# A change to a kernel

A Trainium2 kernel in raw Bass. Each change is traced through the code before it is run; then its result is given, and at the end why.

## The inputs

From the reference program:

~~~python
D_MODEL = 1024
BATCH = 1
SEQ = 1024
DEPTH = 1
PLE_DIM = 256
D_CONF = D_MODEL // 2
D_SC = D_MODEL // 2
N_GROUPS_CONF = 8
N_GROUPS_SC = 8
CONF_KERNEL = 31
SC_KERNEL = 3
FFN_KERNEL = 3
D_FF = 2816
EPS = 1e-6
W_IN_COLS = 2 * D_CONF + 3 * D_SC + 2 * D_MODEL
GRID_W = 64
CTX_LEN = 256
D_MIX = D_MODEL
D_ATTN = D_MIX // 2
D_POOL = D_MIX - D_ATTN
MLA_HEADS = 4
QK_NOPE_DIM = 128
QK_ROPE_DIM = 64
QK_HEAD_DIM = QK_NOPE_DIM + QK_ROPE_DIM
V_HEAD_DIM = D_ATTN // MLA_HEADS
Q_LORA_RANK = 256
KV_LORA_RANK = 128
ROPE_AXIS_DIM = QK_ROPE_DIM // 2
ROPE_BASE = 10000.0
POOL_WINDOWS = (2, 4, 8, 16)
POOL_GROUPS = len(POOL_WINDOWS)
POOL_GROUP_DIM = D_POOL // POOL_GROUPS
Q_BLOCK = 128
NORM_EPS = 1e-6
OFF_CQ = 0
OFF_CKV = OFF_CQ + Q_LORA_RANK
OFF_KR = OFF_CKV + KV_LORA_RANK
OFF_GA = OFF_KR + QK_ROPE_DIM
OFF_PIN = OFF_GA + D_ATTN
OFF_GP = OFF_PIN + D_POOL
D_IN_PROJ = OFF_GP + D_POOL
_drawn_inputs = setup_inputs
def setup_inputs(seed=0):
    out = dict(first_inputs(seed))
    for name, value in second_inputs(seed + 1).items():
        if name != "x":
            out[name + "_2"] = value
    return out
def setup_inputs(seed=0):
    import zlib
    import numpy as np
    out = dict(_drawn_inputs(seed))
    spreads = {}
    factors = {'b_gate': 8.0,
     'conv_a_b': 4.79,
     'ln_a_g': 3.21,
     'ln_a_b': 8.0,
     'conv_f_b': 6.214,
     'g_ple': 7.987,
     'ctx_2': 8.0,
     'c_ctx_2': 8.0,
     'b_mod_2': 5.488,
     'norm_g_2': 3.107,
     'q_lora_g_2': 8.0,
     'w_uq_2': 4.478,
     'kv_lora_g_2': 8.0,
     'q_norm_g_2': 8.0,
     'k_norm_g_2': 8.0,
     'pool_scale_2': 4.412}
    for name, (base, spread) in spreads.items():
        noise = np.random.default_rng([zlib.crc32(name.encode()), seed]).standard_normal(out[name].shape)
        drawn = base * np.exp(spread * noise) if base else spread * noise
        out[name] = __import__('jax').numpy.asarray(drawn.astype(out[name].dtype))
    for name, factor in factors.items():
        out[name] = (out[name] * factor).astype(out[name].dtype)
    return out
~~~

## The kernel

This version passes the check below. Parts that the changes do not touch are left out, as marked.

~~~python
import concourse.bass as bass
from concourse import mybir
from contextlib import ExitStack
F32 = mybir.dt.float32
F32R = mybir.dt.float32r
ALU = mybir.AluOpType
ACT = mybir.ActivationFunctionType
AX = mybir.AxisListType
P = 128
S = 1024
D = 1024
KD = D // P
H = 512
# ... lines 14 to 16 left out
DFF = 2816
NF = DFF // P
NDC = 6
PAIRS = NF - 2
MODG = 3 * D // H
PLE = 256
# ... lines 23 to 27 left out
EPS = 1e-6
# ... lines 29 to 40 left out
COL = {}
# ... lines 42 to 44 left out
        COL[_name] = _at
        _at += _n
SLABS = {}
_at = 0
for _name, _n in (("glu", 2 * KC), ("short", 3 * KC), ("mix_b", 2 * KD), ("mix_a", 2 * KD), ("wo", KD),
                  ("ffn", 4), ("down", 4 * (NDC - 1) + 2), ("w_ple", 2), ("ple", KD), ("mla_in", 4), ("ga", 4),
                  ("pin", 4), ("w_pool", 2), ("pool", 4), ("heads", HEADS), ("out", KD), ("end", 0)):
    SLABS[_name] = _at
    _at += _n
# ... lines 54 to 60 stand in the diff
    _at += _n
class Lin:
    def __init__(self, c, n=0, i=0):
        self.c, self.n, self.i = c, n, i
    def __add__(self, k):
        return Lin(self.c + k, self.n, self.i)
    def val(self, k=0):
        return self.c + k + self.n * self.i if self.n else self.c + k
    def half(self):
        return self.c // 2 + (self.n // 2) * self.i if self.n else self.c // 2
    @property
    def slot(self):
        assert self.n % 2 == 0
        return self.c % 2
# ... lines 75 to 77 left out
def build_program(nc, A, out, ydram, fdram):
    KB4 = 4096
    TB = 4160
    def at(name, shape, dtype, offset):
        return nc.alloc_sbuf_tensor_at(name, shape, dtype, offset=offset)
# ... lines 83 to 85 left out
    o_xah = o_wlo + 2 * KB4
# ... lines 87 to 95 left out
    whi = at("whi", [P, 2, 1024], F32R, o_whi)
    wlo = at("wlo", [P, 2, 1024], F32R, o_wlo)
# ... lines 98 to 101 left out
    R = at("resid", [P, 8, S], F32, o_r)
    ident = at("ident", [P, P], F32, o_c)
    ones = at("ones", [P, P], F32, o_c + 512)
# ... lines 105 to 109 left out
    T = [at(f"t{k}", [P, TB // 4], F32, o_t + k * TB) for k in range(4)]
    rbc = at("rbc", [P, S], F32, o_rbc)
# ... lines 112 to 119 left out
    tcf = at("tok_comb", [P, 4, 4, H], F32, o_xal)
    tch = at("tok_comb_hi", [P, 4, 4, H], F32R, o_xah)
    tcl = at("tok_comb_lo", [P, 4, 4, H], F32R, o_xal)
    wsum = at("w_sums", [P, 4, S], F32, o_xbh)
    wraw = at("w_raw_1", [P, 4, S], F32, o_xbl)
    fraw = [at("f_raw_a", [P, 4, S], F32, o_xal), at("f_raw_b", [P, 4, S], F32, o_xbl + 4 * KB4), at("f_raw_c", [P, 4, S], F32, o_xbl)]
    FSLOT = (0, 1, 2, 0, 1, 0)
    modacc = [at("mod_acc_0", [P, 2, H], F32, o_t + TB), at("mod_acc_1", [P, 2, H], F32, o_t + 2 * TB)]
    xcols = [at("x_columns_0", [P, 4, S], F32, o_xbl + 4 * KB4), at("x_columns_1", [P, 4, S], F32, o_xbh + 4 * KB4)]
    cstage = at("ctx_nat", [P, 2, D], F32, o_xah + 4 * KB4)
    pstage = at("p_nat", [P, 8, PLE], F32, o_xah + 6 * KB4)
    ctxT = at("ctx_t", [P, KD, CTX], F32, o_xal + 6 * KB4)
    hch = at("hc_hi", [P, KD, CTX], F32R, o_xah + 6 * KB4)
    hcl = at("hc_lo", [P, KD, CTX], F32R, o_xal + 6 * KB4)
    S1 = at("sum_sq", [P, S], F32, o_xah)
    S2 = at("sum_sq_g", [P, S], F32, o_xah + KB4)
    Q1 = at("sq", [P, S], F32, o_xal)
    Q2 = at("sq_g", [P, S], F32, o_xal + KB4)
    wpleh = at("w_ple_hi", [P, 2, D], F32R, o_xah + 2 * KB4)
    wplel = at("w_ple_lo", [P, 2, D], F32R, o_xal + 2 * KB4)
    wpoolh = at("w_pool_hi", [P, 4, P], F32R, o_t + 15360)
    wpooll = at("w_pool_lo", [P, 4, P], F32R, o_t + 15360 + 2048)
    ga = at("silu_gate_a", [P, HEADS, S], F32, o_xal)
    cqT = at("cq_t", [P, 2, S], F32, o_xal + 4 * KB4)
    hT = at("h_t", [P, 8, S], F32, o_xbl)
    cosb = at("cosb", [ROPE, S], F32, o_xah)
    sinb = at("sinb", [ROPE, S], F32, o_xah + KB4)
# ... lines 147 to 182 left out
    PS = nc.alloc_psum_tensor("ps", [P, 4096], F32)
    ST, SC, MODB = 2048, 3584, 3072
    sems = {}
    def sem(name):
        if name not in sems:
            sems[name] = nc.alloc_semaphore(name)
        return sems[name]
    def pair(job, a=0, b=1024, p=P):
        return PS[0:p, 1024 * job.slot + a:1024 * job.slot + b]
    def x_pair(job):
        return PS[:, ST + 1024 * job.slot:ST + 1024 * (job.slot + 1)]
    def f32(ap):
        return ap.bitcast(F32)
# ... lines 196 to 204 left out
    pair_free = [sem("pair_free0"), sem("pair_free1")]
    job_done, split_done, slab_begun = sem("job_done"), sem("split_done"), sem("slab_begun")
# ... lines 207 to 215 stand in the diff
        return wsum[:, r, H:S]
    def comb_source(u, n):
        return raw_part(u, {0: 0, 1: 1, 6: 3}[n]) if n in (0, 1, 6) else wsum_part({2: 1, 3: 2, 4: 0, 5: 3}[n])
    def comb_source_ready(engine, q, u, n):
        if n == 0:
            engine.wait_ge(sem(f"st_raw{u % 2}"), q * 128 + 64 * (u // 2 + 1))
# ... lines 222 to 229 stand in the diff
        return slice(H * (n % 2), H * (n % 2 + 1)), n // 2
    def free(job):
        return pair_free[job.slot], job.half() + 1
    def settle(engine):
        engine.wait_ge(sem("consts_in"), 48)
    def sync_program(sp):
        def load(slab, dst_cols, src, first=False):
# ... lines 237 to 242 left out
        def slabk(slab, w, kts, c, n=P, r0=0):
            load(slab, raw[:, slab.slot, 0:kts * n].rearrange("p (k n) -> p k n", n=n),
                 w[ds(r0, kts * P), ds(c, n)].rearrange("(k p) n -> p k n", p=P))
        w_in, w_up, w_down = A["w_in"][0], A["w_up"][0], A["w_down"][0]
        L = Lin(SLABS["glu"])
# ... lines 248 to 268 left out
        def x_columns(u, m):
            to = xcols[u][:, m, :] if isinstance(m, int) else xcols[u][:, ds(m), :].rearrange("p o n -> p (o n)")
# ... lines 271 to 295 left out
        def f_store(src, t):
            sp.wait_ge(sem("f_ready"), t + 1)
# ... lines 298 to 312 stand in the diff
        f_store(T[1], 0)
        sp.wait_ge(job_done, JOBS["ffn"] + 4)
# ... lines 315 to 320 left out
                f_store(T[1], q * 2 + (2 + u))
# ... lines 322 to 346 stand in the diff
            for u in range(2):
                slab8(Lin(SLABS["ple"] + u, 2, q), A["w_ple_gate"][0], q * (2 * P) + u * P)
        w2 = A["w_in_2"][0]
        L = Lin(SLABS["mla_in"])
# ... lines 351 to 353 left out
        sp.dma_start(cosb[:, :], A["rope_cos"]).then_inc(sem("rope_in"), 16)
        sp.dma_start(sinb[:, :], A["rope_sin"]).then_inc(sem("rope_in"), 16)
        L = Lin(SLABS["ga"])
# ... lines 357 to 363 left out
        L = Lin(SLABS["pin"])
# ... lines 365 to 373 left out
        def head_slab(h):
            L = Lin(SLABS["heads"] + h)
            src = raw[:, L.slot, :]
# ... lines 377 to 395 left out
        L = Lin(SLABS["out"])
# ... lines 397 to 410 left out
    def pool_program(pool, n_slabs):
        def split(slab, first=False, lag=0, hi=None, lo=None, n=1024):
            src = raw[:, slab.slot, 0:n]
            if hi is None:
                hi, lo = whi[:, slab.slot, :], wlo[:, slab.slot, :]
            elif len(hi.shape) == 3:
                src = src.rearrange("p (k n) -> p k n", k=hi.shape[1])
            pool.wait_ge(raw_in[slab.slot], (slab.half() + 1) * 16)
            if not first:
                pool.wait_ge(slab_begun, slab.val(-lag))
            nc.gpsimd.tensor_tensor(small[:, 106 + slab.slot:107 + slab.slot], ones[:, 0:1], ones[:, 0:1], ALU.mult)
            nc.gpsimd.tensor_scalar(hi, src, 1.0, 0.0, ALU.mult, ALU.add).then_inc(sem("split_hi"), 1)
            pool.wait_ge(sem("split_hi"), slab.val(1))
            nc.gpsimd.tensor_tensor(lo, src, f32(hi), ALU.subtract).then_inc(split_done, 1)
        pool.wait_ge(sem("consts_set"), 2)
        split(Lin(0), True)
        split(Lin(1), True)
        def comb_split(q, u, n):
            g = 7 * u + n
# ... lines 430 to 450 stand in the diff
                            comb_split(q, u, n)
# ... lines 452 to 464 stand in the diff
                    split(Lin(SLABS["w_ple"] + u), hi=wpleh[:, :, cols], lo=wplel[:, :, cols])
            if begin == SLABS["pool"]:
                pool.wait_ge(sem("krot_done"), 3)
                for u in range(2):
                    split(Lin(SLABS["w_pool"] + u), hi=wpoolh[:, 2 * u:2 * u + 2, :], lo=wpooll[:, 2 * u:2 * u + 2, :], n=2 * P)
# ... lines 470 to 479 left out
                        pool.wait_ge(sem("rs"), 8 * h + t + 1)
# ... lines 481 to 489 left out
    def tensor_program(pe):
        mm = nc.tensor.matmul
        def split_products(dst, whk, wlk, rhk, rlk, first, last, begun=None):
            n = len(dst)
            done = None
            for w, r, f, l in ((whk, rhk, True, False), (whk, rlk, False, False), (wlk, rhk, False, True)):
                for j in range(n):
                    ins = mm(dst[j], w, r[j], start=first and f, stop=last and l)
                    if begun is not None:
                        ins.then_inc(slab_begun, begun)
                        begun = None
                    done = ins
            return done
        def gemm(job, slab, rh, rl, kts, wcol, new_slab=True, n=1024, each_k=None, waited=KD, order=None,
                 col0=0, p=P, begins=1, weights=None, between=None, read=None):
            if job.n or job.c >= 2:
                pe.wait_ge(pair_free[job.slot], job.half())
            if new_slab:
                pe.wait_ge(split_done, slab.val(1))
            cuts = [(a, min(a + H, n)) for a in range(0, n, H)]
            order = order or range(kts)
            for n_k, k in enumerate(order):
                if between is not None:
                    between(n_k)
                if each_k is not None and k < waited:
                    pe.wait_ge(each_k[0], each_k[1] + (k + 1))
                if weights is None:
                    w = slice(wcol(k), wcol(k) + P)
                    wh, wl = whi[0:p, slab.slot, w], wlo[0:p, slab.slot, w]
                else:
                    wh, wl = (x[0:p, wcol(k)[0], wcol(k)[1]] for x in weights)
                last = split_products(
                    [pair(job, a, b) for a, b in cuts], wh, wl,
                    [rh[0:p, k, col0 + a:col0 + b] for a, b in cuts],
                    [rl[0:p, k, col0 + a:col0 + b] for a, b in cuts],
                    k == order[0], k == order[-1], begins if new_slab and k == order[0] else None)
                if read is not None and k == read[0]:
                    last.then_inc(read[1], 1)
            last.then_inc(job_done, 1)
# ... lines 529 to 534 left out
        def transposes(job, srcs):
            if job.n or job.c >= 2:
                pe.wait_ge(pair_free[job.slot], job.half())
            for j, src in enumerate(srcs):
                last = nc.tensor.transpose(pair(job, j * P, j * P + P), src, ident[:, :])
            last.then_inc(job_done, 1)
        def column_sums(src, n, at_col, ready, count):
            pe.wait_ge(ready, count)
            for t in range(n):
                last = mm(PS[:, SC + at_col + t:SC + at_col + t + 1], src[:, t * P:(t + 1) * P],
                          ones[:, 0:1], start=True, stop=True)
            last.then_inc(sem("cols_pe"), 1)
# ... lines 547 to 603 left out
        J, L = Lin(JOBS["mix_b"]), Lin(SLABS["mix_b"])
# ... lines 605 to 617 left out
        J, L = Lin(JOBS["mix_a"]), Lin(SLABS["mix_a"])
# ... lines 619 to 624 left out
        for m in range(KD):
# ... lines 626 to 629 left out
            last.then_inc(sem("xt_pe"), 1)
# ... lines 631 to 648 stand in the diff
            for j in range(4):
                for n in range(2):
                    o = SC + 64 + 2 * j + n
                    last = mm(PS[:, o:o + 1], modacc[g % 2][:, n, j * P:(j + 1) * P], ones[:, 0:1], start=True, stop=True)
            last.then_inc(sem("mod_pe"), 1)
        J, L = Lin(JOBS["ffn"]), Lin(SLABS["ffn"])
        def up_sums(n):
            if n == 6:
                column_sums(rbc, 8, 0, sem("ss_done"), 9)
# ... lines 658 to 660 left out
        gemm(J, L, XBh, XBl, KD, w8, each_k=(sem("fx_lo"), 0), between=up_sums)
        gemm(J + 1, L + 1, XBh, XBl, KD, w8, between=up_scale)
        gemm(J + 2, L + 2, XBh, XBl, KD, w8)
        gemm(J + 3, L + 3, XBh, XBl, KD, w8, read=(3, sem("b12_read")))
        def combination(q, u, n):
            g = 7 * u + n
# ... lines 667 to 674 stand in the diff
                pe.wait_ge(sem("st_copied"), q * 4 + (u + 1))
            else:
                pe.wait_ge(sem("st_read"), q * 40 + (10 * u + (1, 3, 4, 6, 7, 9)[n - 1]))
# ... lines 678 to 683 left out
            for k in range(4):
                w = slice(cols.start + k * P, cols.start + (k + 1) * P)
                for i, (wp, bp) in enumerate(((whi, bh), (whi, bl), (wlo, bh))):
                    last = mm(o, wp[:, s, w], bp[:, k, :], start=k == 0 and i == 0, stop=k == 3 and i == 2)
            last.then_inc(sem("st_done"), 1)
        pe.wait_ge(pair_free[0], (Lin(JOBS["ffn"]) + 4).half())
        with pe.Fori(0, PAIRS // 4) as q:
# ... lines 691 to 723 stand in the diff
                for g in range(MODG):
                    if 8 * g + 7 in mod_rows_at(of // 8, of % 8):
# ... lines 726 to 748 stand in the diff
        for m in range(1, KD):
            gemm(J + 2 * m, L + m, XBh, XBl, KD, w8)
            p_product(J + (2 * m + 1), m)
        def part_sums(src, at_col, final=False):
            for t in range(8):
                last = mm(PS[:, SC + at_col + t:SC + at_col + t + 1], src[:, t * P:(t + 1) * P], ones[:, 0:1], start=True, stop=True)
            if final:
                last.then_inc(sem("cols_pe"), 1)
        J, L = Lin(JOBS["mla_in"]), Lin(SLABS["mla_in"])
# ... lines 758 to 761 left out
        gemm(J, L, hch, hcl, KD, w8, n=CTX)
# ... lines 763 to 805 left out
        j, L = Lin(JOBS["ga"]), Lin(SLABS["ga"])
        gemm(j, L, XBh, XBl, KD, w8, between=key_sums)
# ... lines 808 to 815 left out
        J, L = Lin(JOBS["pin"]), Lin(SLABS["pin"])
        for gq in range(4):
            gemm(J + gq, L + gq, XBh, XBl, KD, w8, begins=3 if gq == 2 else 1)
        J, L = Lin(JOBS["pool"]), Lin(SLABS["pool"])
# ... lines 820 to 852 left out
        def query_product(h, c, col, at_bank, sums=None):
# ... lines 854 to 879 left out
        def scores(g, a, k0, k1, sums=None):
# ... lines 881 to 1015 left out
        J, L = Lin(JOBS["out"]), Lin(SLABS["out"])
# ... lines 1017 to 1028 left out
    def one(f):
        return f[0], 1
    cqs = at("sq_cq", [P, 2, S], F32, o_xah + 4 * KB4)
    var, sd, rcp = small[:, 0:16], small[:, 16:32], small[:, 32:48]
    ssq, c_ss = small[:, 48:56], small[:, 56:58]
# ... lines 1034 to 1037 left out
    tmp8, tmp8b = small[:, 110:118], small[:, 118:126]
# ... lines 1039 to 1041 left out
    def scalar_program(act):
        fn = nc.scalar.activation
        def root(n, count):
            act.wait_ge(sem("var"), count)
            fn(sd[:, 0:n], var[:, 0:n], ACT.Sqrt).then_inc(sem("sd"), 1)
# ... lines 1047 to 1054 left out
            act.wait_ge(sem("row_var"), t + 1)
            fn(sd[:, t:t + 1], var[:, t:t + 1], ACT.Sqrt).then_inc(sem("row_sd"), 1)
# ... lines 1057 to 1149 left out
                act.wait_ge(sem("ss_done"), q * 2 + (u + 1))
                fn(T[3][:, 0:S], tile(R, m), ACT.Square).then_inc(sem("fx_sq"), 1)
# ... lines 1152 to 1161 left out
        act.wait_ge(sem("cols_pe"), 2)
# ... lines 1163 to 1167 left out
            act.wait_ge(sem("tc_dve"), subs)
            fn(tch[:, j, :, :], tcf[:, j, :, :], ACT.Copy).then_inc(sem("tc_act"), 1)
# ... lines 1170 to 1174 left out
        def weight_hi(q, g):
            u, n = g // 7, g % 7
            cols, s = ring(g % 4)
            comb_source_ready(act, q, u, n)
            act.wait_ge(sem("st_done"), q * 28 + (g + 1))
            fn(whi[:, s, cols], comb_source(u, n), ACT.Copy).then_inc(sem("st_hi"), 1)
        act.wait_ge(slab_begun, SLABS["ffn"] + 4)
# ... lines 1182 to 1185 left out
        act.wait_ge(job_done, JOBS["ffn"] + 4)
# ... lines 1187 to 1193 stand in the diff
            g = 7 * u
            act.wait_ge(sem("st_done"), q * 28 + (4 + 7 * u + 1))
            act.wait_ge(sem("st_read"), q * 40 + (10 * u + 9))
            fn(T[3][:, 0:H], PS[:, 0:H], ACT.Copy).then_inc(sem("st_copied"), 1)
# ... lines 1198 to 1206 left out
            act.wait_ge(sem("st_read"), q * 40 + (10 + 10 * u + 8))
            act.wait_ge(sem("f_out"), t * 16)
# ... lines 1209 to 1211 left out
        with act.Fori(0, PAIRS // 4 - 1) as q:
            for u in range(4):
# ... lines 1214 to 1242 stand in the diff
                    if t == 0:
                        act.wait_ge(sem("st_read"), 10 * PAIRS + 10)
                    else:
                        act.wait_ge(sem("c_sq"), 1)
# ... lines 1247 to 1254 stand in the diff
                    fn(ctxT[:, :, t * P:(t + 1) * P], pair(J).rearrange("p (m n) -> p m n", n=P), ACT.Copy).then_inc(*one(free(J)))
                for k in range(2):
# ... lines 1257 to 1270 stand in the diff
        act.wait_ge(sem("gx_ready"), 1)
        for m in range(8):
            fn(ctxT[:, m, :], ctxT[:, m, :], ACT.Identity, scale=Gc[:, m:m + 1], bias=mod_sb[:, m, 1:2]).then_inc(sem("hc_f"), 1)
        act.wait_ge(sem("hc_f"), 8)
        fn(hch[:, :, :], ctxT[:, :, :], ACT.Copy).then_inc(sem("hc_f"), 1)
        with act.Fori(0, KD - 1) as m:
            act.wait_ge(*free(Lin(JOBS["ple"], 2, m)))
            fn(T[1][:, 0:S], T[0][:, 0:S], ACT.Sigmoid).then_inc(sem("pg_sig"), 1)
# ... lines 1279 to 1281 left out
            fn(Q1[:, :], tile(R, m), ACT.Square).then_inc(sem("q12"), 1)
            fn(Q2[:, :], tile(R, m), ACT.Square, scale=dcol("g_final", m)).then_inc(sem("q12"), 1)
# ... lines 1284 to 1288 left out
        J = Lin(JOBS["mla_in"])
# ... lines 1290 to 1343 left out
                act.wait_ge(sem("cols_pe"), 6)
# ... lines 1345 to 1432 left out
    def vector_program(dve):
        tt, ts, stt = nc.vector.tensor_tensor, nc.vector.tensor_scalar, nc.vector.scalar_tensor_tensor
        marks = [0]
        steps = [0]
        def link(ins):
            steps[0] += 1
            ins.then_inc(sem("chain"), 1)
            dve.wait_ge(sem("chain"), steps[0])
# ... lines 1441 to 1444 left out
        def rstd(n, width, cols, count, roots, dg=None, dcount=None, at_col=0, to=None, src=None):
            dve.wait_ge(sem("cols_pe"), cols)
            ts(var[:, 0:n], PS[:, SC + at_col:SC + at_col + n] if src is None else src, 1.0 / width, EPS, ALU.mult, ALU.add).then_inc(sem("var"), 1)
            dve.wait_ge(sem("sd"), count)
            to = rcp[:, 0:n] if to is None else to
            link(nc.vector.reciprocal(to, sd[:, 0:n]))
            if dg is not None:
                diagonals(dg, n, to)
# ... lines 1453 to 1459 left out
            ts(var[:, t:t + 1], ssq[:, t:t + 1], 1.0 / D, EPS, ALU.mult, ALU.add).then_inc(sem("row_var"), 1)
        def x_rcp(t):
            dve.wait_ge(sem("row_sd"), t + 1)
# ... lines 1463 to 1485 left out
        after_all(sem("mod_mac"), 1)
# ... lines 1487 to 1495 left out
        def read_mod(g):
            dve.wait_ge(sem("mod_pe"), g + 1)
            if isinstance(g, int):
                to, bias = mod_sb[:, 4 * g:4 * g + 4, :], tab[:, COL["b_mod_2"] + 4 * g:COL["b_mod_2"] + 4 * g + 4]
            else:
                to, bias = mod_sb[:, ds(g * 4, 4), :], tab[:, ds(g * 4 + COL["b_mod_2"], 4)]
            tt(to, PS[:, SC + 64:SC + 72].rearrange("p (t n) -> p t n", n=2),
               bias.unsqueeze(2).to_broadcast([P, 4, 2]), ALU.add).then_inc(sem("mod_read"), 1)
# ... lines 1504 to 1506 left out
                ts(acc, w, cs[:, 0, n:n + 1], None, ALU.mult).then_inc(sem("mod_mac"), 1)
            else:
                dve.wait_ge(sem("mod_mac"), macs + (2 * k + n - 1))
                stt(acc, w, cs[:, k, n:n + 1], acc, ALU.mult, ALU.add).then_inc(sem("mod_mac"), 1)
# ... lines 1511 to 1617 left out
        after_all(sem("ss_done"), 1)
# ... lines 1619 to 1622 left out
            tt(rbc[:, :], rbc[:, :], T[3][:, 0:S], ALU.add).then_inc(sem("ss_done"), 1)
# ... lines 1624 to 1633 left out
                dve.wait_ge(sem("ss_done"), q * 2 + (u + 2))
# ... lines 1635 to 1638 left out
            dve.wait_ge(sem("tc_act"), ready)
            if n:
                dve.wait_ge(sem("tc_dve"), n)
            tt(tcf[:, to, :, :], tcf[:, a, :, :], tcf[:, b, :, :], ALU.subtract).then_inc(sem("tc_dve"), 1)
# ... lines 1643 to 1647 left out
                dve.wait_ge(sem("f_out"), t * 16)
            ts(T[1][:, 0:S], T[0][:, 0:S], dcol("conv_f_w", t), dcol("conv_f_b", t), ALU.mult, ALU.add).then_inc(sem("fc_tap"), 1)
        def taps(t):
            for w in range(1, TAPS_F):
                dve.wait_ge(sem("fc_tap"), t * 3 + w)
                stt(T[1][:, 0:S], T[0][:, w:w + S], dcol("conv_f_w", t + NF * w), T[1][:, 0:S],
                    ALU.mult, ALU.add).then_inc(sem("fc_tap"), 1)
# ... lines 1655 to 1664 left out
        def first_product(t):
            dve.wait_ge(sem("gelu"), t + 1)
            tt(T[1][:, 0:S], T[1][:, 0:S], T[2][:, 0:S], ALU.mult).then_inc(sem("f_ready"), 1)
        def weight_sums(q, u):
# ... lines 1669 to 1676 left out
            tt(s2, s1, a11, ALU.subtract).then_inc(sem("st_sum"), 1)
# ... lines 1678 to 1683 stand in the diff
            n = [0]
            def product(k):
                dve.wait_ge(sem("st_done"), q * 28 + (4 + 7 * u + k + 1))
                return PS[:, H * k:H * (k + 1)]
            def step(ins):
                ins.then_inc(sem("st_read"), 1)
            def after(k):
                dve.wait_ge(sem("st_read"), q * 40 + (10 + 10 * u + k))
            kept, summed = T[3][:, first], T[3][:, second]
            P2 = product(1)
            dve.wait_ge(sem("st_copied"), q * 4 + (u + 2))
# ... lines 1695 to 1701 left out
            if following is not None:
                weight_sums(*following)
            P5 = product(4)
            after(4)
# ... lines 1706 to 1724 stand in the diff
        def token_low(j):
            dve.wait_ge(sem("tc_act"), 17 + j)
            tt(tcl[:, j, :, :], tcf[:, j, :, :], f32(tch[:, j, :, :]), ALU.subtract).then_inc(sem("tc_dve"), 1)
        after_all(sem("st_read"), 10)
        after_all(sem("st_copied"), 1)
        after_all(sem("st_done"), 4)
        first_gate(0)
        first_tap(0)
# ... lines 1733 to 1740 stand in the diff
        token_low(3)
        first_tap(1)
        taps(1)
        first_up(1)
        first_product(1)
        with dve.Fori(0, PAIRS // 4 - 1) as q:
            for u in range(4):
                comb_pair(q, u, (q, u + 1))
# ... lines 1749 to 1760 stand in the diff
            tt(R[:, m, :], pair(J), R[:, m, :], ALU.add).then_inc(*one(free(J)))
# ... lines 1762 to 1767 stand in the diff
                    tt(XAl[:, 4 + k, :], pair(J), f32(XAh[:, 4 + k, :]), ALU.subtract).then_inc(*one(free(J)))
            for m in range(8):
                down(c, m)
                if mod_rows_at(c, m):
                    for r in mod_rows_at(c, m):
                        g, k = r // 8, r % 8
                        if r == 0:
                            dve.wait_ge(sem("f_out"), 16 * NF)
                        if k == 4 and g:
                            read_mod(g - 1)
                        dve.wait_ge(sem(f"modw_in{r % 4}"), 16 * (r // 4 + 1))
                        for n in range(2):
# ... lines 1780 to 1795 stand in the diff
        link(ts(tmp8b, mod_sb[:, 8:16, 1], 1.0, None, ALU.add))
        tt(Gc, tmp8b, ngc, ALU.mult).then_inc(sem("gx_ready"), 1)
        link(ts(tmp8, mod_sb[:, 8:16, 0], 1.0, None, ALU.add))
# ... lines 1799 to 1828 left out
        dve.wait_ge(sem("cols_pe"), 4)
# ... lines 1830 to 1833 left out
        stt(var[:, 8:16], tot[:, 0, :], EPS / D, tot[:, 1, :], ALU.mult, ALU.add).then_inc(sem("var"), 1)
        dve.wait_ge(sem("sd"), 4)
# ... lines 1836 to 1852 left out
        dve.wait_ge(sem("cols_pe"), 5)
        link(nc.vector.tensor_copy(krc, PS[:, SC + 32:SC + 32 + KT]))
        rstd(KT, 128, 5, 5, 4, dgck[:, :, :])
        J = Lin(JOBS["mla_in"])
# ... lines 1857 to 1934 left out
            nc.vector.reciprocal(rsum4[:, t % 4:t % 4 + 1], rsum4[:, t % 4:t % 4 + 1]).then_inc(sem("rs"), 1)
# ... lines 1936 to 2064 left out
    for half in (0, 32):
# ... lines 2066 to 2083 left out
    arrays, A = {}, {}
# ... lines 2085 to 2087 left out
        A[name] = nc.dram_tensor(f"in_{name}", a.shape, mybir.dt.from_np(a.dtype), kind="ExternalInput").ap()
    out = nc.dram_tensor("out_x", (1, S, D), F32, kind="ExternalOutput").ap()
    ydram = nc.dram_tensor("y_scratch", (8, P, S), F32, kind="Internal").ap()
    fdram = nc.dram_tensor("f_scratch", (NF, P, S), F32, kind="Internal").ap()
# ... lines 2092 to 2094 left out
~~~

## The check

Each version is built for the chip and then run in the instruction-level simulator with its race detector on. The run must end, and the outputs must be finite and agree with the reference within bounds. A version can fail by a data race, a semaphore race, a deadlock, NaN or inf, wrong values, a read of memory that it has not written, or a refusal by the build. The simulator fills memory that was never written with NaN and refuses most reads of bytes that still belong to an earlier tile.

## Change 1, to the kernel above

~~~diff
--- before.py
+++ after.py
@@ -54,7 +54,7 @@
 JOBS = {}
 _at = 0
 for _name, _n in (("x", 8), ("glu", 2 * KC), ("short", 3 * KC), ("mix_b", 2 * KD), ("mix_a", 2 * KD), ("wo", KD),
-                  ("ffn", 4), ("down0", 8), ("ctx", 2), ("p", 2), ("down", 8 * (NDC - 2)), ("ffn_end", 8),
+                  ("ffn", 4), ("down0", 16), ("ctx", 2), ("p", 2), ("down", 8 * (NDC - 3)), ("ffn_end", 8),
                   ("ple", 2 * KD), ("mla_in", 6), ("ga", 4), ("pin", 4), ("pool", 8), ("heads", 0),
                   ("out", KD), ("end", 0)):
     JOBS[_name] = _at
@@ -207,9 +207,13 @@
     def f_parts(c):
         return ((XAh[:, 0:4, :], XAl[:, 0:4, :]), (XBh[:, 4:8, :], XBl[:, 4:8, :]), (XBh[:, 0:4, :], XBl[:, 0:4, :]))[FSLOT[c]]
     def f_tiles(c):
-        return 4 if c < NDC - 1 else 2
+        return 4 if c else 2
+    def f_base(c):
+        return 4 * c - 2 if c else 0
     def down_job(c):
-        return Lin(JOBS["down0"]) if c == 0 else Lin(JOBS["ffn_end"]) if c == NDC - 1 else Lin(JOBS["down"] + 8 * (c - 1))
+        return Lin(JOBS["down0"] + 8 * c) if c < 2 else Lin(JOBS["ffn_end"]) if c == NDC - 1 else Lin(JOBS["down"] + 8 * (c - 2))
+    def down_slab_at(c):
+        return Lin(SLABS["down"] + f_base(c))
     def raw_part(u, r):
         return raw[:, r // 2, H * (r % 2):H * (r % 2 + 1)] if u % 2 == 0 else wraw[:, r, H:S]
     def wsum_part(r):
@@ -222,8 +226,8 @@
         elif n in (2, 3, 5):
             engine.wait_ge(sem("st_sum"), q * 16 + (4 * u + {2: 2, 3: 3, 5: 4}[n]))
     def mod_rows_at(c, m):
-        j = 8 * c + m - 2
-        return range(min(48, (7 * j + 4) // 5), min(48, (7 * (j + 1) + 4) // 5)) if j >= 0 else range(0)
+        j = 8 * c + m - 8
+        return range(min(48, (3 * j + 1) // 2), min(48, (3 * j + 4) // 2)) if j >= 0 else range(0)
     def mod_row_buffer(r):
         return T[3 * (r % 2)][:, H * (r // 2 % 2):H * (r // 2 % 2 + 1)]
     def ring(n):
@@ -298,15 +302,16 @@
             to = fdram[t] if isinstance(t, int) else fdram[ds(t, 1)].rearrange("o p n -> (o p) n")
             sp.dma_start(to, src[:, 0:S]).then_inc(sem("f_out"), 16)
         def f_load(c):
+            a = f_base(c)
             for u in range(f_tiles(c) // 2):
-                sp.dma_start(fraw[FSLOT[c]][:, 2 * u:2 * u + 2, :], fdram[4 * c + 2 * u:4 * c + 2 * u + 2].rearrange("t p n -> p t n")
+                sp.dma_start(fraw[FSLOT[c]][:, 2 * u:2 * u + 2, :], fdram[a + 2 * u:a + 2 * u + 2].rearrange("t p n -> p t n")
                              ).then_inc(sem(f"load_in{2 * (c % 2) + u}"), 16)
         def down_slab(c, k):
-            L = Lin(SLABS["down"] + 4 * c + k)
-            if c < NDC - 1:
-                slabk(L, w_down, 4, k * 2 * P, 2 * P, c * 4 * P)
+            L = down_slab_at(c) + k
+            if c:
+                slabk(L, w_down, 4, k * 2 * P, 2 * P, f_base(c) * P)
             else:
-                slabk(L, w_down, 2, k * H, H, c * 4 * P)
+                slabk(L, w_down, 2, k * H, H)
         up_slabs(Lin(SLABS["ffn"]), 0)
         sp.wait_ge(split_done, SLABS["ffn"] + 4)
         comb_raw(0, 0, 2 * P)
@@ -322,25 +327,41 @@
         sp.wait_ge(sem("st_split"), 7 * (PAIRS - 1))
         down_slab(0, 0)
         down_slab(0, 1)
+        sp.wait_ge(sem("f_out"), 16 * (NF - 2))
+        sp.wait_ge(sem("st_done"), 4 + 7 * PAIRS - 4)
+        f_load(0)
         f_store(T[1], NF - 2)
-        sp.wait_ge(sem("f_out"), 16 * (NF - 1))
-        sp.wait_ge(sem("st_done"), 4 + 7 * PAIRS - 3)
-        f_load(0)
+        sp.wait_ge(sem("st_done"), 4 + 7 * PAIRS - 1)
+        f_load(1)
         sp.wait_ge(sem("st_done"), 4 + 7 * PAIRS)
         sp.dma_start(cstage[:, :, :], A["ctx_2"][0].rearrange("(t p) f -> p t f", p=P)).then_inc(sem("ctx_p_in"), 16)
         sp.dma_start(pstage[:, :, :], A["p"][0, 0].rearrange("(t p) f -> p t f", p=P)).then_inc(sem("ctx_p_in"), 16)
-        f_load(1)
-        down_slab(0, 2)
         f_store(T[1], NF - 1)
-        down_slab(0, 3)
-        f_load(2)
-        for n in range(4, 4 * (NDC - 1) + 2):
-            down_slab(n // 4, n % 4)
-            if n in (7, 11, 19):
-                sp.wait_ge(job_done, down_job({7: 0, 11: 1, 19: 3}[n]).val(8))
-                if n == 19:
+        def mod_rows(rs):
+            for r in rs:
+                if r == 0:
+                    sp.wait_ge(sem("st_read"), 10 * PAIRS + 10)
+                    sp.wait_ge(sem("f_ready"), NF)
+                if r >= 4:
+                    sp.wait_ge(sem("mod_mac"), 2 * r - 5)
+                sp.dma_start(mod_row_buffer(r), A["w_mod_2"][0][(r % 8) * P:(r % 8 + 1) * P, (r // 8) * H:(r // 8 + 1) * H]
+                             ).then_inc(sem(f"modw_in{r % 4}"), 16)
+        mod_rows(range(0, 4))
+        issued = [4]
+        def rows_until(j):
+            to = mod_rows_at(j // 8, j % 8).stop + 1
+            mod_rows(range(issued[0], min(48, to)))
+            issued[0] = max(issued[0], to)
+        for n in range(2, 4 * (NDC - 1) + 2):
+            c, k = (n + 2) // 4, (n + 2) % 4
+            down_slab(c, k)
+            if n in (3, 5, 9, 17):
+                if n > 3:
+                    sp.wait_ge(job_done, down_job({5: 0, 9: 1, 17: 3}[n]).val(8))
+                if n == 17:
                     sp.wait_ge(sem("f_out"), 16 * NF)
-                f_load({7: 3, 11: 4, 19: 5}[n])
+                f_load({3: 2, 5: 3, 9: 4, 17: 5}[n])
+            rows_until(2 * n + 1)
         for u in range(2):
             slabk(Lin(SLABS["w_ple"] + u), A["w_ple"][0], 2, u * H, H)
         with sp.Fori(0, KD // 2) as q:
@@ -430,21 +451,15 @@
             cols, s = ring(g % 4)
             pool.wait_ge(sem("st_hi"), q * 28 + (g + 1))
             nc.gpsimd.tensor_tensor(wlo[:, s, cols], comb_source(u, n), f32(whi[:, s, cols]), ALU.subtract).then_inc(sem("st_split"), 1)
-        def comb_token_lo(n):
-            pool.wait_ge(sem("tc_act"), 17 + n)
-            pool.wait_ge(sem("tc_dve"), 4)
-            nc.gpsimd.tensor_tensor(tcl[:, n, :, :], tcf[:, n, :, :], f32(tch[:, n, :, :]), ALU.subtract).then_inc(sem("tc_pool"), 1)
         def f_low(c):
             hi, lo = f_parts(c)
-            for k in (0, 3) if c == 0 else range(f_tiles(c)):
-                pool.wait_ge(sem("f_hi"), 4 * c + k + 1)
+            for k in (2, 3) if c == 1 else range(4):
+                pool.wait_ge(sem("f_hi"), f_base(c) + k + 1)
                 nc.gpsimd.tensor_tensor(lo[:, k, :], fraw[FSLOT[c]][:, k, :], f32(hi[:, k, :]), ALU.subtract).then_inc(sem("f_lo"), 1)
         for begin, end, lag in ((2, SLABS["ffn"] + 4, 0), (SLABS["ple"], SLABS["w_pool"], 0),
                                 (SLABS["pool"], SLABS["heads"], 0),
                                 (SLABS["out"] + 2, n_slabs, 0)):
             if begin == SLABS["ple"]:
-                comb_token_lo(0)
-                comb_token_lo(1)
                 with pool.Fori(0, PAIRS // 4) as q:
                     for u in range(4):
                         for n in range(7):
@@ -452,13 +467,14 @@
                 L = Lin(SLABS["down"])
                 pool.wait_ge(sem("st_done"), 4 + 7 * PAIRS - 2)
                 split(L)
-                f_low(0)
                 pool.wait_ge(sem("st_done"), 4 + 7 * PAIRS)
                 split(L + 1)
-                for c in range(NDC):
-                    for k in range(2 if c in (0, NDC - 1) else 4):
-                        split(L + (4 * c + k + (2 if c == 0 else 0)))
-                        if k == (2 if c == NDC - 2 else 1) and c < NDC - 1:
+                for c in range(1, NDC):
+                    for k in range(4):
+                        split(down_slab_at(c) + k)
+                        if (c, k) == (1, 0):
+                            f_low(1)
+                        if k == 1 and c < NDC - 1:
                             f_low(c + 1)
                 for u in range(2):
                     cols = slice(u * H, u * H + H)
@@ -631,18 +647,19 @@
             if m == 0:
                 warm(3)
             gemm(Lin(JOBS["wo"] + m), Lin(SLABS["wo"] + m), XAh, XAl, KD, w8, each_k=(sem("mx_lo"), 0) if m == 0 else None)
-        def ffn_down(c, begins=1, sums=None, between=None):
-            J, L = down_job(c), Lin(SLABS["down"] + 4 * c)
+        def ffn_down(c, between=None):
+            J, L = down_job(c), down_slab_at(c)
             hi, lo = f_parts(c)
             kts = f_tiles(c)
             per = 8 // kts
+            def first_lows(k):
+                pe.wait_ge(*((sem("tc_dve"), 11 + k) if k < 2 else (sem("f_lo"), k - 1)))
             for m in range(KD):
-                if sums is not None and m >= 3:
-                    sums(m - 3)
                 if between is not None:
                     between(m)
                 gemm(J + m, L + m // per, hi, lo, kts, lambda k: k * (P * per) + (m % per) * P, new_slab=m % per == 0,
-                     begins=begins if m == 0 else 1, each_k=(sem("f_lo"), 4 * c - 2) if m == 0 else None)
+                     begins=3 if (c, m) == (NDC - 1, 4) else 1, between=first_lows if (c, m) == (1, 0) else None,
+                     each_k=None if m or c == 1 else (sem("f_lo"), f_base(c) - 4) if c else (sem("tc_dve"), 8))
         def mod_columns(g, macs):
             settle(pe)
             pe.wait_ge(sem("mod_mac"), macs)
@@ -667,8 +684,7 @@
             cols, s = ring(g % 4)
             o = PS[:, H * n:H * (n + 1)]
             if n in (2, 3, 4, 6) and u == 0:
-                ready = {2: ("tc_pool", 1), 3: ("tc_pool", 2), 4: ("tc_dve", 5), 6: ("tc_dve", 6)}[n]
-                pe.wait_ge(sem(ready[0]), ready[1])
+                pe.wait_ge(sem("tc_dve"), {2: 5, 3: 6, 4: 7, 6: 8}[n])
                 if n == 2:
                     pe.wait_ge(pair_free[1], (Lin(JOBS["ffn"]) + 5).half())
             if n == 0:
@@ -691,33 +707,6 @@
             for u in range(4):
                 for n in range(7):
                     combination(q, u, n)
-        J, L = Lin(JOBS["down0"]), Lin(SLABS["down"])
-        pe.wait_ge(pair_free[0], J.half())
-        pe.wait_ge(pair_free[1], J.half())
-        pe.wait_ge(split_done, L.val(1))
-        hi, lo = f_parts(0)
-        pe.wait_ge(sem("st_copied"), PAIRS + 1)
-        pe.wait_ge(sem("st_read"), 10 * PAIRS + 4)
-        for k in range(4):
-            if k in (0, 3):
-                pe.wait_ge(sem("f_lo"), k // 3 + 1)
-            else:
-                pe.wait_ge(sem("tc_dve"), k + 6)
-            for m in range(2):
-                w = slice(k * 2 * P + m * P, k * 2 * P + m * P + P)
-                last = split_products([pair(J + m, 0, H), pair(J + m, H, S)], whi[:, 0, w], wlo[:, 0, w],
-                                      [hi[:, k, 0:H], hi[:, k, H:S]], [lo[:, k, 0:H], lo[:, k, H:S]], k == 0, k == 3,
-                                      1 if k == 0 and m == 0 else None)
-                if k == 3:
-                    last.then_inc(job_done, 1)
-        for m in range(2, KD):
-            gemm(J + m, L + m // 2, hi, lo, 4, lambda k: k * 2 * P + (m % 2) * P, new_slab=m % 2 == 0)
-        for t in range(2):
-            pe.wait_ge(sem("cs_ready"), t + 1)
-            transposes(Lin(JOBS["ctx"] + t), [cstage[:, t, k * P:(k + 1) * P] for k in range(KD)])
-        for k in range(2):
-            pe.wait_ge(sem("ctx_p_in"), 32)
-            transposes(Lin(JOBS["p"] + k), [pstage[:, t, k * P:(k + 1) * P] for t in range(8)])
         def columns_due(c):
             def hook(m):
                 of = 8 * c + m - 3
@@ -726,23 +715,29 @@
                         pe.wait_ge(sem("mod_read"), g + 1)
                         mod_columns(g, 16 * (g + 1) + 1)
             return hook
-        for c in range(1, NDC - 1):
+        J, L = Lin(JOBS["down0"]), Lin(SLABS["down"])
+        pe.wait_ge(pair_free[0], J.half())
+        pe.wait_ge(pair_free[1], J.half())
+        pe.wait_ge(split_done, L.val(1))
+        pe.wait_ge(sem("st_copied"), PAIRS + 1)
+        pe.wait_ge(sem("st_read"), 10 * PAIRS + 4)
+        ffn_down(0)
+        ffn_down(1, columns_due(1))
+        for t in range(2):
+            pe.wait_ge(sem("cs_ready"), t + 1)
+            transposes(Lin(JOBS["ctx"] + t), [cstage[:, t, k * P:(k + 1) * P] for k in range(KD)])
+        for k in range(2):
+            pe.wait_ge(sem("ctx_p_in"), 32)
+            transposes(Lin(JOBS["p"] + k), [pstage[:, t, k * P:(k + 1) * P] for t in range(8)])
+        for c in range(2, NDC):
             ffn_down(c, between=columns_due(c))
-        def square_sums(m):
-            pe.wait_ge(sem("fx_sq"), 9 + m)
-            for t in range(8):
-                last = mm(PS[:, SC + 128 + 8 * m + t:SC + 129 + 8 * m + t], T[1 + 2 * (m % 2)][:, t * P:(t + 1) * P],
-                          ones[:, 0:1], start=True, stop=True)
-            last.then_inc(sem("cols_pe") if m == KD - 1 else sem("ss_done"), 1)
         def end_sums(n):
-            if n in (2, 4):
-                square_sums(n // 2 + 5)
-        ffn_down(NDC - 1, 3, square_sums)
+            if n == 4:
+                column_sums(rbc, 8, 128, sem("ss_done"), 16)
         def p_product(J, m):
             gemm(J, None, XAh[:, 4:6, :], XAl[:, 4:6, :], 2, lambda k: (k, slice(m * P, m * P + P)), new_slab=False,
                  weights=(wpleh, wplel))
         J, L = Lin(JOBS["ple"]), Lin(SLABS["ple"])
-        square_sums(5)
         gemm(J, L, XBh, XBl, KD, w8, each_k=(sem("fx_lo"), 8), between=end_sums)
         broadcast(T[0][:, 0:1024].rearrange("p (t n) -> p t n", n=P), 8, 3)
         p_product(J + 1, 0)
@@ -1187,7 +1182,7 @@
         weight_hi(0, 3)
         def f_hi(c, ks):
             for k in ks:
-                act.wait_ge(sem(f"load_in{2 * (c % 2) + k // 2}"), (0 if c % 2 else 96) + 16 * (c // 2 + 1))
+                act.wait_ge(sem(f"load_in{2 * (c % 2) + k // 2}"), (0 if c % 2 else 96) + 16 * (c // 2 + (0 if c % 2 == 0 and k >= 2 else 1)))
                 fn(f_parts(c)[0][:, k, :], fraw[FSLOT[c]][:, k, :], ACT.Copy).then_inc(sem("f_hi"), 1)
         def comb_out(q, u, final=False):
             t = q * 4 + (u + 2)
@@ -1214,29 +1209,11 @@
                 comb_out(q, u)
         for u in range(4):
             comb_out(PAIRS // 4 - 1, u, u == 3)
-        f_hi(0, (2, 3))
+        f_hi(1, range(4))
         gelu(NF - 1)
-        def mod_rows(rs):
-            for r in rs:
-                if r == 0:
-                    act.wait_ge(sem("st_read"), 10 * PAIRS + 10)
-                    act.wait_ge(sem("f_ready"), NF)
-                if r >= 4:
-                    act.wait_ge(sem("mod_mac"), 2 * r - 5)
-                act.dma_start(mod_row_buffer(r), A["w_mod_2"][0][(r % 8) * P:(r % 8 + 1) * P, (r // 8) * H:(r // 8 + 1) * H]
-                              ).then_inc(sem(f"modw_in{r % 4}"), 16)
-        f_hi(1, range(4))
-        mod_rows(range(0, 4))
-        f_hi(2, range(4))
-        issued = [4]
-        def rows_until(c, m):
-            to = min(48, mod_rows_at(c, m).stop + 2)
-            mod_rows(range(issued[0], to))
-            issued[0] = max(issued[0], to)
         for c in range(NDC):
-            if c >= 3:
-                rows_until(*{3: (1, 1), 4: (3, 0), 5: (4, 1)}[c])
-                f_hi(c, range(f_tiles(c)))
+            if c >= 2:
+                f_hi(c, range(4))
             if c == 0:
                 for t in range(2):
                     act.wait_ge(sem("ctx_p_in"), 32)
@@ -1247,8 +1224,7 @@
                     fn(rbc[:, :], cstage[:, t, :], ACT.Square, accum_out=c_ss[:, t:t + 1]).then_inc(sem("c_sq"), 1)
                 act.wait_ge(sem("row_var"), 9)
                 fn(sd[:, 8:10], var[:, 8:10], ACT.Sqrt).then_inc(sem("row_sd"), 1)
-            if c == 1:
-                rows_until(0, 7)
+            if c == 2:
                 for t in range(2):
                     J = Lin(JOBS["ctx"] + t)
                     act.wait_ge(job_done, J.val(1))
@@ -1257,14 +1233,14 @@
                     J = Lin(JOBS["p"] + k)
                     act.wait_ge(job_done, J.val(1))
                     fn(XAh[:, 4 + k, :], pair(J), ACT.Copy).then_inc(sem("pt_hi"), 1)
-        rows_until(4, 7)
         for m in range(KD):
             act.wait_ge(*free(Lin(JOBS["ffn_end"] + m)))
             fn(XBh[:, m, :], R[:, m, :], ACT.Copy, scale=col("g_ple", m)).then_inc(sem("fx_hi"), 1)
-            act.wait_ge(sem("mod_pe"), MODG)
-            if m >= 2:
-                act.wait_ge(sem("ss_done"), m + 8)
-            fn(T[1 + 2 * (m % 2)][:, 0:S], R[:, m, :], ACT.Square).then_inc(sem("fx_sq"), 1)
+            act.wait_ge(sem("mod_pe"), MODG - 1)
+            act.wait_ge(sem("mod_mac"), 16 * MODG + 1)
+            if m >= 3:
+                act.wait_ge(sem("ss_done"), m + 7)
+            fn(T[1 + 2 * (m % 2)][:, 0:S] if m else rbc[:, :], R[:, m, :], ACT.Square).then_inc(sem("fx_sq"), 1)
         root(8, 3)
         act.wait_ge(sem("bc_pe"), 3)
         fn(rbc[:, :], PS[:, ST:ST + S], ACT.Copy).then_inc(sem("rbc_ready"), 1)
@@ -1678,6 +1654,10 @@
             tt(s3, a11, a21, ALU.subtract).then_inc(sem("st_sum"), 1)
             dve.wait_ge(sem("st_sum"), q * 16 + (i4 + 2))
             tt(s4, a12, s2, ALU.subtract).then_inc(sem("st_sum"), 1)
+        def f_low(c, k):
+            hi, lo = f_parts(c)
+            dve.wait_ge(sem("f_hi"), f_base(c) + k + 1)
+            tt(lo[:, k, :], fraw[FSLOT[c]][:, k, :], f32(hi[:, k, :]), ALU.subtract).then_inc(sem("tc_dve"), 1)
         def comb_pair(q, u, following):
             t = q * 4 + (u + 2)
             first, second = slice(0, H), slice(H, S)
@@ -1706,19 +1686,22 @@
             dve.wait_ge(sem("f_ready"), t)
             step(tt(T[2][:, second], P5, kept, ALU.add))
             step(tt(summed, P5, summed, ALU.add))
+            if following is None:
+                f_low(0, 0)
             P3 = product(5)
             after(6)
             step(tt(T[0][:, 2 + H:2 + S], P3, summed, ALU.add))
             after(7)
             step(tt(T[0][:, 2 + H:2 + S], T[0][:, 2 + H:2 + S], rbc[:, second], ALU.mult))
+            if following is None:
+                f_low(0, 1)
             step(tt(T[2][:, first], product(6), kept, ALU.add))
             after(9)
             step(tt(T[2][:, 0:S], T[2][:, 0:S], rbc[:, :], ALU.mult))
+            taps(t)
             if following is None:
-                for k in (1, 2):
-                    dve.wait_ge(sem("f_hi"), k + 1)
-                    tt(f_parts(0)[1][:, k, :], fraw[FSLOT[0]][:, k, :], f32(f_parts(0)[0][:, k, :]), ALU.subtract).then_inc(sem("tc_dve"), 1)
-            taps(t)
+                f_low(1, 0)
+                f_low(1, 1)
             after(10)
             dve.wait_ge(sem("gelu"), t + 1)
             tt(T[1][:, 0:S], T[1][:, 0:S], T[2][:, 0:S], ALU.mult).then_inc(sem("f_ready"), 1)
@@ -1733,8 +1716,10 @@
         taps(0)
         first_up(0)
         token_comb(3)
+        token_low(0)
+        token_low(1)
+        first_product(0)
         token_low(2)
-        first_product(0)
         first_gate(1)
         dve.wait_ge(sem("b12_read"), 1)
         weight_sums(0, 0)
@@ -1749,12 +1734,6 @@
         q = PAIRS // 4 - 1
         for u in range(4):
             comb_pair(q, u, (q, u + 1) if u < 3 else None)
-        dve.wait_ge(sem("c_sq"), 2)
-        ts(var[:, 8:10], c_ss[:, 0:2], 1.0 / D, EPS, ALU.mult, ALU.add).then_inc(sem("row_var"), 1)
-        dve.wait_ge(sem("row_sd"), 9)
-        link(nc.vector.reciprocal(rcp[:, 8:10], sd[:, 8:10]))
-        for t in range(2):
-            ts(cstage[:, t, :], cstage[:, t, :], rcp[:, 8 + t:9 + t], None, ALU.mult).then_inc(sem("cs_ready"), 1)
         def down(c, m):
             J = down_job(c) + m
             dve.wait_ge(job_done, J.val(1))
@@ -1762,6 +1741,13 @@
         dve.wait_ge(sem("cs"), 2)
         for c in range(NDC - 1):
             if c == 1:
+                dve.wait_ge(sem("c_sq"), 2)
+                ts(var[:, 8:10], c_ss[:, 0:2], 1.0 / D, EPS, ALU.mult, ALU.add).then_inc(sem("row_var"), 1)
+                dve.wait_ge(sem("row_sd"), 9)
+                link(nc.vector.reciprocal(rcp[:, 8:10], sd[:, 8:10]))
+                for t in range(2):
+                    ts(cstage[:, t, :], cstage[:, t, :], rcp[:, 8 + t:9 + t], None, ALU.mult).then_inc(sem("cs_ready"), 1)
+            if c == 2:
                 for k in range(2):
                     J = Lin(JOBS["p"] + k)
                     dve.wait_ge(sem("pt_hi"), k + 1)
@@ -1780,16 +1766,17 @@
                             mod_mac(k, n, mod_row_buffer(r), 16 * g + 1, g % 2)
         for m in range(KD + 1):
             if m < KD:
-                J = Lin(JOBS["ffn_end"] + m)
-                dve.wait_ge(job_done, J.val(1))
-                tt(R[:, m, :], pair(J), R[:, m, :], ALU.add).then_inc(*one(free(J)))
+                down(NDC - 1, m)
+            if m == 3:
+                read_mod(MODG - 1)
             if m >= 1:
                 dve.wait_ge(sem("fx_hi"), 8 + m)
                 stt(XBl[:, m - 1, :], R[:, m - 1, :], col("g_ple", m - 1), f32(XBh[:, m - 1, :]), ALU.mult, ALU.subtract).then_inc(sem("fx_lo"), 1)
-        dve.wait_ge(sem("cols_pe"), 3)
-        link(nc.vector.tensor_reduce(tmp8, PS[:, SC + 128:SC + 192].rearrange("p (m t) -> p t m", t=8), AX.X, ALU.add))
-        rstd(8, D, 3, 3, 3, T[0][:, 0:1024].rearrange("p (t n) -> p t n", n=P), src=tmp8)
-        read_mod(MODG - 1)
+            if m >= 2:
+                dve.wait_ge(sem("fx_sq"), 8 + m)
+                dve.wait_ge(sem("ss_done"), m + 7)
+                tt(rbc[:, :], rbc[:, :], T[1 + 2 * ((m - 1) % 2)][:, 0:S], ALU.add).then_inc(sem("ss_done"), 1)
+        rstd(8, D, 3, 3, 3, T[0][:, 0:1024].rearrange("p (t n) -> p t n", n=P), at_col=128)
         dve.wait_ge(sem("mod_read"), 7)
         gfc = tab[:, COL["g_final"]:COL["g_final"] + 8]
         ngc = tab[:, COL["norm_g_2"]:COL["norm_g_2"] + 8]
~~~

### Trace

1. Hunks in order.
- `JOBS`: down0 8→16, down 32→24; with ffn_end's 8 the total stays 48.
- Helpers: `f_tiles`, `f_base`, `down_job`, `down_slab_at`, `mod_rows_at`. The two-tile chunk moves from c=5 to c=0.
- SP: `f_load`, `down_slab`, earlier `f_load(0)` and `f_load(1)`, and the modulation-row DMAs, moved here from ACT.
- Pool: token lows removed, `f_low` and the slab split loop rearranged.
- PE `ffn_down`: new waits, and `begins=3` at (5,4). The combination now waits on `tc_dve`.
- PE: the handwritten down0 is replaced by `ffn_down(0)`. ctx/p transposes move after chunk 1. `square_sums` becomes one `column_sums(rbc, ...)`.
- ACT: `load_in` counts, `f_hi` order, squares into rbc/T[3]/T[1].
- DVE: `f_low`, token lows 0 and 1, cs block moved, running sum in rbc, `read_mod(5)` at m=3.

2. Chunk arithmetic. NF=22, NDC=6. Bases are 0,2,6,10,14,18 and tile counts 2,4,4,4,4,4, so 22 tiles. Slabs: chunk 0 has 2 of [2 k-tiles x 512], the others 4 of [4 x 256], so 22, matching `4*(NDC-1)+2`. The SP loop gives n=2 → (1,0), n=9 → (2,3), n=21 → (5,3). Consistent.

3. Do the load counts meet? Chunk 0 issues only u=0, so `load_in0` reaches 112 and `load_in1` stays at 96. Chunk 2 waits 128 on `load_in0` and, for k>=2, 112 on `load_in1`. Chunk 4 waits 144 and 128. Odd chunks wait 16, 32, 48. All agree. Can `f_load(2)` help meet the wait of chunk 0? SP first passes `f_ready >= 22`, which follows DVE `f_low(0,1)`, which follows `f_hi >= 2`; ordered.

4. Are the early loads safe? `f_load(0)` fills XAl tiles 0,1, the bytes of `tcl[:,0]`, after `st_done` 140 of 144. The outstanding products are n=3..6. By the ready table, n=2 waits for the first token low; the exact operand line is left out. `f_load(1)` writes XBl[4:8] after 143, with only n=6 outstanding; that product waits for token low 3 and takes its weights from `wraw[:,3]` in the first half of XBl. No conflict in the printed lines.

5. `tc_dve` tally: four combinations give 4, token lows 0..3 give 5..8, matching {2:5,3:6,4:7,6:8}. `f_low(0,0)`, `(0,1)`, `(1,0)`, `(1,1)` give 9..12. `ffn_down(0)` waits 8+k+1 = 9,10, and `first_lows` waits 11,12, then `f_lo` 1,2. Chunk 2 waits `f_lo` 2+k+1 = 3..6, and Pool delivers two for chunk 1, then four. Correct. DVE waits `f_hi >= 1` before its seventh `st_read` step. If ACT's first chunk-0 highs stood after its `st_read ... +8` wait, a cycle would result; their lines are left out, so the verdict cannot rest there.

6. Modulation rows: index j=8c+m-8 yields rows 0,1; 2; 3,4; and so on, with row 47 at j=31, which is (4,7). Row r>=4 waits `mod_mac >= 2r-5`, exactly both macs of row r-4. Group 1 ends at j=10, PE takes it at j=13, and DVE's `read_mod(1)` at row 20 is also j=13, after `down`. PE does the columns before that gemm, so no cycle. At SP n=6, row 9 waits for row 5 at absolute index 11, which needs slab 3, already loaded. At n=19, row 47 waits for row 43 at index 36, slab 16, also loaded.

7. SP/Pool cycle through `f_load(5)`? It is issued after slab 17 loads. The load's own wait is left out; reuse of its raw slot needs the split of slab 15. Pool splits (4,1), slab 15, and only then enters `f_low(5)`. `down_job(3)` finishing needs slabs up to 13. No cycle.

8. Final sums: `ss_done` starts at 9, and tile j's add brings it to j+9, so 16 at j=7, which `column_sums` waits for. ACT's m=3 overwrites T[3] after count 10, tile 1's add. T[1] was `modacc_0`, whose last reader is group 4, covered by `mod_pe >= 5`. T[3] as row buffer is covered by `mod_mac >= 97`. Closed.

9. What is the effect of moving the four-tile chunk to c=5? `FSLOT[5]=0`, so `f_parts(5)` is XAh[:,0:4] and XAl[:,0:4], and `f_tiles(5)=4` makes every gemm m=0..7 read tiles 0,1,2,3. Formerly it read only tiles 0,1.

10. Who else uses tiles 2 and 3? `wpleh = at("w_ple_hi", [P, 2, D], F32R, o_xah + 2 * KB4)` covers 8192..16383 from o_xah, precisely tiles 2 and 3 at 4096 bytes each. `wplel` covers the same tiles of XAl. Both are written by Pool in `split(Lin(SLABS["w_ple"] + u), hi=wpleh..., lo=wplel...)`.

11. Does a wait hold that split until chunk 5 ends? Let D be `SLABS["down"]`; w_ple slabs are D+22 and D+23. The split waits for `raw_in` and `slab_begun >= slab.val(0)`, hence D+22 and D+23. In chunk 5, (5,0) brings the count to D+19 and (5,2) to D+20. At (5,4), `begins=3` fires on the first matmul of slab D+20, giving D+23. Both w_ple waits pass there, as does slab D+21's wait. Pool's order is split D+21, then w_ple 0 and 1; the printed loop has no further wait.

12. Could `raw_in` cover it? w_ple 0 goes into the raw slot of slab D+20, whose split precedes (5,4); w_ple 1 follows split D+21. SP's last row wait concerns row 43, index 36, before chunk 5. None involves the end of (5,4)..(5,7). PE meanwhile reads `hi[:,2]`, `hi[:,3]` and their lows in (5,4) at k=2,3 and again in (5,5), (5,6), (5,7). Pool's write of `wpleh[:, :, 0:512]` overlaps `hi[:,2:4,0:512]`. The Trainium skill's architecture page says engines run in parallel and synchronise only through semaphores, so nothing orders them.

13. Weighing: the write-after-read conflict on XAh/XAl tiles 2,3 is unordered by every printed wait, independent of left-out lines. The raced weights would also corrupt the last down products, but the detector meets the unordered accesses first. The forecast is a data race between Pool's w_ple split and PE's chunk-5 reads.

Verdict before the run: it fails with a data race (chance of passing: 6 in 100).

### Result

The version failed with a data race.

~~~text
RaceCondition: Single-core race (core 0)
WRITE(w_ple_hi_98) without proper synchronization with prior op READ(xa_hi_52) which is PE instruction #5581, but this WRITE is only synchronized with PE instructions through #5565.
Prior Instruction I-6547 :  PE Matmult out=[dt.float32@ps_set:[[4096, 128], [1, 512]]] in=[dt.float32r@xa_hi_52_set+2048:[[8192, 128], [1, 512]], dt.float32r@wlo_51_set+512:[[2048, 128], [1, 128]]] start_tensor_calc=False stop_tensor_calc=False tile_size=(128, 128) tile_position=(0, 0) 
Current Instruction I-1184 :  PL TensorScalarPtr out=[dt.float32r@w_ple_hi_98_set:[[2048, 128], [1024, 2], [1, 512]]] in=[dt.float32@raw_49_set:[[2048, 128], [1, 1024]], 1, 0] op0=AluOpType.mult reverse0=False op1=AluOpType.add reverse1=False apply_transpose=False is_tensor_scalar_addr=False is_scalar_tensor_tensor=False is_tensor_tensor_scan=False negate_second_output=False  update:S[split_hi]++1
~~~

## Trying a fix

Steps 9 to 13 found it: `f_tiles(5)=4` set it off. PE #5565 is the `begins=3` matmul at (5,4); #5581, sixteen later, reads XAh tile 2 while I-1184 writes `w_ple_hi`. Only PE's completion of job (5,7) covers all readers, so Pool must wait for that before splitting.

~~~diff
--- before.py
+++ after.py
@@ -477,4 +477,5 @@
                         if k == 1 and c < NDC - 1:
                             f_low(c + 1)
+                pool.wait_ge(job_done, down_job(NDC - 1).val(8))
                 for u in range(2):
                     cols = slice(u * H, u * H + H)
~~~

`down_job(5).val(8)` equals `JOBS["ple"]`, the count after the eighth chunk-5 job, so every read of tiles 2 and 3, high and low, precedes both splits. Pool has already split slab D+21 and finished `f_low(5)`, so PE can reach the count without Pool; the loads of the later slabs merely queue. The increments come from PE in order, so later ones are safe. The remaining risk is a second fault in the reordered final sums or in left-out lines. Chance of passing: 87 in 100.

The patched version passed the check.

The pass confirms that, in the simulator, the new `job_done` wait orders both w_ple splits after chunk 5; the patched version was not run on a chip. The patch cures the fault. It gives up Pool's overlap with (5,4) to (5,7) for those splits. The first ple split, queued behind them, could pass its own `slab_begun` wait at (5,6), so it gives up its overlap with (5,6) and (5,7). That later loads "merely queue" leans on the left-out wait in `load`. The change's other hunks were not tested alone.

## Why change 1 failed

The rule is that a write onto aliased bytes must be ordered after their last read. A `slab_begun` increment on a gemm's first matmul shows of that gemm only that it has begun, and here a `raw_in` wait covers the load but not the end of chunk 5's reads. It comes from the printed code, and the Trainium skill's architecture page agrees.

Before the change chunk 5 read only tiles 0 and 1, and chunk 3, the slot's earlier user, had ended. A chip could overwrite live operands and give wrong sums; not run.

The trace in hindsight. The forecast was right. Step 11 decided it, with steps 9 and 10 supplying the overlap, and the recount of those three holds. Steps 4, 5 and 7 leaned on left-out lines (the combination's operand, ACT's first chunk-0 highs, the load's own wait) and said so for each. The patched version touches none of those parts, so its pass supports them in the simulator but does not strictly settle them. The trace named no second fault, and the run showed none.

To carry over. When a chunk grows into more tiles, list every buffer aliased on the added tiles and check that its writer is ordered after the last read. A bulk semaphore increment placed on a gemm's first matmul orders nothing after that matmul.
